# Rebalancing of semaphore waits and DMA queues: gate, value, conv, output-projection and FFN-down phases, with row loads moved to the GpSimd queue

A Trainium2 kernel in raw Bass, reviewed for correctness before it was run.

## The reference

~~~python
import jax, jax.numpy as jnp
from jax import lax
import numpy as np
D_MODEL = 2048
BATCH = 1
SEQ = 512
DEPTH = 1
W_CONV = D_MODEL // 2
CONV_GROUPS = 8
W_MLSTM = D_MODEL - W_CONV
N_HEADS_M = 4
HEAD_DIM_M = W_MLSTM // N_HEADS_M
CONV_WIDTH = 3
CHUNK = 64
D_FF = 5632
LN_EPS = 1e-5
HEAD_NORM_EPS = 1e-6
N_IN = 3 * W_CONV + 4 * W_MLSTM + 2 * N_HEADS_M
kernel_name = "hybrid_shortconv_mlstm_convffn_deepnorm"
def causal_dwconv(u, w, b=None):
    s = u.shape[1]
    up = jnp.pad(u, ((0, 0), (CONV_WIDTH - 1, 0), (0, 0)))
    y = w[0] * up[:, 0:s]
    for j in range(1, CONV_WIDTH):
        y = y + w[j] * up[:, j:j + s]
    return y if b is None else y + b
def layer_norm(x, g, b):
    xf = x.astype(jnp.float32)
    mu = jnp.mean(xf, axis=-1, keepdims=True)
    var = jnp.mean(jnp.square(xf - mu), axis=-1, keepdims=True)
    y = (xf - mu) * lax.rsqrt(var + LN_EPS) * g.astype(jnp.float32) + b.astype(jnp.float32)
    return y.astype(x.dtype)
def head_layer_norm(h, g):
    mu = jnp.mean(h, axis=-1, keepdims=True)
    var = jnp.mean(jnp.square(h - mu), axis=-1, keepdims=True)
    return (h - mu) * lax.rsqrt(var + HEAD_NORM_EPS) * g.astype(jnp.float32)
def mlstm_chunkwise(q, k, v, i_pre, f_pre):
    f32 = jnp.float32
    bsz, s, nh, dh = q.shape
    nc = s // CHUNK
    def to_chunks(t):
        return t.astype(f32).reshape(bsz, nc, CHUNK, nh, dh).transpose(1, 0, 3, 2, 4)
    def gate_chunks(t):
        return t.astype(f32).reshape(bsz, nc, CHUNK, nh).transpose(1, 0, 3, 2)
    qc = to_chunks(q) * (dh ** -0.5)
    kc = to_chunks(k)
    vc = to_chunks(v)
    ic = gate_chunks(i_pre)
    lfc = gate_chunks(jax.nn.log_sigmoid(f_pre.astype(f32)))
    causal = jnp.tril(jnp.ones((CHUNK, CHUNK), dtype=bool))
    def step(carry, xs):
        c_state, n_state, m_state = carry
        qb, kb, vb, ib, lfb = xs
        bcum = jnp.cumsum(lfb, axis=-1)
        g_tot = bcum[..., -1]
        log_d = bcum[..., :, None] - bcum[..., None, :] + ib[..., None, :]
        log_d = jnp.where(causal, log_d, -jnp.inf)
        inter_log = bcum + m_state[..., None]
        m_t = jnp.maximum(inter_log, jnp.max(log_d, axis=-1))
        d_w = jnp.exp(log_d - m_t[..., None])
        scores = jnp.einsum('bhtd,bhsd->bhts', qb, kb) * d_w
        inter_w = jnp.exp(inter_log - m_t)
        num = (jnp.einsum('bhts,bhse->bhte', scores, vb)
               + inter_w[..., None] * jnp.einsum('bhtd,bhde->bhte', qb, c_state))
        den = jnp.sum(scores, axis=-1) + inter_w * jnp.einsum('bhtd,bhd->bht', qb, n_state)
        h = num / jnp.maximum(jnp.abs(den), jnp.exp(-m_t))[..., None]
        w_log = g_tot[..., None] - bcum + ib
        m_new = jnp.maximum(g_tot + m_state, jnp.max(w_log, axis=-1))
        w = jnp.exp(w_log - m_new[..., None])
        decay = jnp.exp(g_tot + m_state - m_new)
        c_new = decay[..., None, None] * c_state + jnp.einsum('bhs,bhsd,bhse->bhde', w, kb, vb)
        n_new = decay[..., None] * n_state + jnp.einsum('bhs,bhsd->bhd', w, kb)
        return (c_new, n_new, m_new), h
    init = (jnp.zeros((bsz, nh, dh, dh), f32),
            jnp.zeros((bsz, nh, dh), f32),
            jnp.zeros((bsz, nh), f32))
    _, h = lax.scan(step, init, (qc, kc, vc, ic, lfc))
    return h.transpose(1, 0, 3, 2, 4).reshape(bsz, s, nh, dh)
def hybrid_mixer(x, w_in, b_gates, w_sc_conv, mh_gain, w_out):
    bsz, s, _ = x.shape
    proj = jnp.einsum('bsd,dn->bsn', x, w_in)
    splits = [W_CONV, 2 * W_CONV, 3 * W_CONV,
              3 * W_CONV + W_MLSTM, 3 * W_CONV + 2 * W_MLSTM,
              3 * W_CONV + 3 * W_MLSTM, 3 * W_CONV + 4 * W_MLSTM]
    c_b, c_c, c_h, q, k, v, o, gates = jnp.split(proj, splits, axis=-1)
    y_conv = c_b * causal_dwconv(c_c * c_h, w_sc_conv)
    gates = gates + b_gates
    i_pre, f_pre = gates[..., :N_HEADS_M], gates[..., N_HEADS_M:]
    hd = (bsz, s, N_HEADS_M, HEAD_DIM_M)
    h = mlstm_chunkwise(q.reshape(hd), k.reshape(hd), v.reshape(hd), i_pre, f_pre)
    h = head_layer_norm(h, mh_gain.reshape(N_HEADS_M, HEAD_DIM_M))
    h = jax.nn.sigmoid(o.astype(jnp.float32)).reshape(hd) * h
    y_mlstm = h.reshape(bsz, s, W_MLSTM).astype(x.dtype)
    y = jnp.concatenate([y_conv, y_mlstm], axis=-1)
    return jnp.einsum('bsd,de->bse', y, w_out)
def conv_ffn(x, w_up, w_ffn_conv, b_ffn_conv, w_down):
    hid = jnp.einsum('bsd,df->bsf', x, w_up)
    hid = causal_dwconv(hid, w_ffn_conv, b_ffn_conv)
    val, gate = hid[..., :D_FF], hid[..., D_FF:]
    return jnp.einsum('bsf,fd->bsd', jax.nn.silu(gate) * val, w_down)
def setup_inputs(seed: int = 0) -> dict:
    key = jax.random.key(seed)
    ks = jax.random.split(key, 16)
    beta = (8 * DEPTH) ** -0.25
    nrm = jax.random.normal
    x = nrm(ks[0], (BATCH, SEQ, D_MODEL), jnp.float32)
    col_scale = jnp.ones((N_IN,), jnp.float32)
    col_scale = col_scale.at[2 * W_CONV:3 * W_CONV].set(beta)
    col_scale = col_scale.at[3 * W_CONV + 2 * W_MLSTM:3 * W_CONV + 3 * W_MLSTM].set(beta)
    w_in = nrm(ks[1], (DEPTH, D_MODEL, N_IN), jnp.float32) * (D_MODEL ** -0.5) * col_scale
    b_i = 0.1 * nrm(ks[2], (DEPTH, N_HEADS_M), jnp.float32)
    b_f = jnp.linspace(3.0, 6.0, N_HEADS_M, dtype=jnp.float32) + 0.1 * nrm(ks[3], (DEPTH, N_HEADS_M), jnp.float32)
    b_gates = jnp.concatenate([b_i, b_f], axis=-1)
    w_sc_conv = nrm(ks[4], (DEPTH, CONV_WIDTH, W_CONV), jnp.float32) * (CONV_WIDTH ** -0.5)
    mh_gain = 1.0 + 0.02 * nrm(ks[5], (DEPTH, W_MLSTM), jnp.float32)
    w_out = nrm(ks[6], (DEPTH, D_MODEL, D_MODEL), jnp.float32) * (D_MODEL ** -0.5) * beta
    ln1_g = 1.0 + 0.02 * nrm(ks[7], (DEPTH, D_MODEL), jnp.float32)
    ln1_b = 0.02 * nrm(ks[8], (DEPTH, D_MODEL), jnp.float32)
    w_up = nrm(ks[9], (DEPTH, D_MODEL, 2 * D_FF), jnp.float32) * (D_MODEL ** -0.5)
    w_ffn_conv = nrm(ks[10], (DEPTH, CONV_WIDTH, 2 * D_FF), jnp.float32) * (CONV_WIDTH ** -0.5)
    b_ffn_conv = 0.02 * nrm(ks[11], (DEPTH, 2 * D_FF), jnp.float32)
    w_down = nrm(ks[12], (DEPTH, D_FF, D_MODEL), jnp.float32) * (D_FF ** -0.5) * beta
    ln2_g = 1.0 + 0.02 * nrm(ks[13], (DEPTH, D_MODEL), jnp.float32)
    ln2_b = 0.02 * nrm(ks[14], (DEPTH, D_MODEL), jnp.float32)
    return {"x": x, "w_in": w_in, "b_gates": b_gates, "w_sc_conv": w_sc_conv,
            "mh_gain": mh_gain, "w_out": w_out, "ln1_g": ln1_g, "ln1_b": ln1_b,
            "w_up": w_up, "w_ffn_conv": w_ffn_conv, "b_ffn_conv": b_ffn_conv,
            "w_down": w_down, "ln2_g": ln2_g, "ln2_b": ln2_b}
def reference(x, w_in, b_gates, w_sc_conv, mh_gain, w_out, ln1_g, ln1_b,
              w_up, w_ffn_conv, b_ffn_conv, w_down, ln2_g, ln2_b):
    alpha = (2 * DEPTH) ** 0.25
    for l in range(DEPTH):
        mix = hybrid_mixer(x, w_in[l], b_gates[l], w_sc_conv[l], mh_gain[l], w_out[l])
        x = layer_norm(alpha * x + mix, ln1_g[l], ln1_b[l])
        ff = conv_ffn(x, w_up[l], w_ffn_conv[l], b_ffn_conv[l], w_down[l])
        x = layer_norm(alpha * x + ff, ln2_g[l], ln2_b[l])
    return x
_drawn_inputs = setup_inputs
def setup_inputs(seed=0):
    import zlib
    import numpy as np
    out = dict(_drawn_inputs(seed))
    spreads = {}
    factors = {'mh_gain': 21.367,
     'ln1_g': 2.709,
     'ln1_b': 2.721,
     'b_ffn_conv': 6.774,
     'ln2_g': 7.7,
     'ln2_b': 7.74}
    for name, (base, spread) in spreads.items():
        noise = np.random.default_rng([zlib.crc32(name.encode()), seed]).standard_normal(out[name].shape)
        drawn = base * np.exp(spread * noise) if base else spread * noise
        out[name] = __import__('jax').numpy.asarray(drawn.astype(out[name].dtype))
    for name, factor in factors.items():
        out[name] = (out[name] * factor).astype(out[name].dtype)
    return out
~~~

## The kernel before

This version passed the check below.

Parts that the change does not touch are left out, as marked.

~~~python
from contextlib import ExitStack
import concourse.bass as bass
from concourse import mybir
F32 = mybir.dt.float32
F32R = mybir.dt.float32r
ALU = mybir.AluOpType
ACT = mybir.ActivationFunctionType
P = 128
SEQ, D, W_CONV, W_ML, D_FF = 512, 2048, 1024, 1024, 5632
HEADS = 4
HD = W_ML // HEADS
TW = 2048
KD = D // P
NS = SEQ // P
ALPHA = 2.0 ** 0.25
LN_EPS, HEAD_EPS = 1e-5, 1e-6
Q_SCALE = float(HD) ** -0.5
RAW, SPLIT = 3, 2
FCH = 4
GROUPS = D_FF // P // FCH
BODY = 3 * FCH
MIX = [("gates",)]
# ... lines 23 to 26 left out
N_MIX = len(MIX)
N_OUT = 2 * KD
# ... lines 29 to 31 left out
CONV_PEELED = 2
CONV_LOOP0 = CONV0 + 3 * CONV_PEELED
CONV_TURNS = (W_CONV // P - CONV_PEELED) // 2
assert CONV_LOOP0 % RAW == 0 and FF0 % RAW == 2 and BODY % 6 == 0
LAST_QK = {MIX.index(("qk", h, 3)): h for h in range(HEADS)}
B_O, B_S, B_V = 0, 2, 4
SC_AT = [0, 512, 896, 1152]
SC_W = [SEQ - P * j for j in range(NS)]
SC_ALL = sum(SC_W)
Y_CONV = 4096
G_X0, G_X1, G_T1, G_T2 = Y_CONV, Y_CONV + 768, Y_CONV + 1536, Y_CONV + 2048
HN_AT = Y_CONV + 1792
SC_BUF = Y_CONV + 4096 - SC_ALL
def build(nc, x_t, x_rows, w_mix, w_out, w_up, w_down, b_gates, conv_w, gain, ln1_cols, ffn_conv,
          ln1_rows, ln2_rows, ident_in, head_rows_in, causal_in, out):
    ctx = ExitStack()
    with ctx:
        def sb(name, shape, dt=F32, scope=ctx):
            return scope.enter_context(nc.sbuf_tensor(name, shape, dt))
        def sem(name):
            return ctx.enter_context(nc.semaphore(name))
# ... lines 53 to 92 left out
        ps = ctx.enter_context(nc.psum_tensor("ps", [P, 8, 512], F32))
# ... lines 94 to 115 left out
        scores_done, p_raw, p_h, p_l = sem("scores_done"), sem("p_raw"), sem("p_h"), sem("p_l")
        pv_done, norm_step, head_read = sem("pv_done"), sem("norm_step"), sem("head_read")
        head_var, head_std, y_ready = sem("head_var"), sem("head_std"), sem("y_ready")
        y_turned, ym_h, ym_l = sem("y_turned"), sem("ym_h"), sem("ym_l")
        conv_c, conv_u, conv_step, conv_y = sem("conv_c"), sem("conv_u"), sem("conv_step"), sem("conv_y")
        yc_h, yc_l = sem("yc_h"), sem("yc_l")
        z_ready, ln_step, ln_var, ln_std, zn_ready = sem("z_ready"), sem("ln_step"), sem("ln_var"), sem("ln_std"), sem("zn_ready")
        x1_turned, x1_full_s, x1_h, x1_l = sem("x1_turned"), sem("x1_full_s"), sem("x1_h"), sem("x1_l")
        rstd_step = sem("rstd_step")
        pool_step, res_ready = sem("pool_step"), sem("res_ready")
        ff_step, ff_conv, silu_done, prod_ready = sem("ff_step"), sem("ff_conv"), sem("silu_done"), sem("prod_ready")
        h_h, h_l, down_done, added = sem("h_h"), sem("h_l"), sem("down_done"), sem("added")
        gained, out_ready, stored = sem("gained"), sem("out_ready"), sem("stored")
        block = ctx.enter_context(nc.Block())
        def conv_terms(eng, dst, src, pars, step, count):
            eng.tensor_scalar(dst[:, :], src[:, :], pars[2], pars[3], ALU.mult, ALU.add).then_inc(step, 1)
            for lag in (1, 2):
                eng.wait_ge(step, count + lag)
                last = eng.scalar_tensor_tensor(dst[:, lag:SEQ], src[:, 0:SEQ - lag], pars[2 - lag],
                                                dst[:, lag:SEQ], ALU.mult, ALU.add)
                if lag == 1:
                    last.then_inc(step, 1)
            return last
        @block.sync
        def _(sp):
            def load(src, n, s):
                if not (isinstance(n, int) and n < RAW):
                    sp.wait_ge(tile_lo, n - RAW + 1)
                sp.dma_start(raw[:, s % RAW, :], src).then_inc(raw_in[s % RAW], 16)
            def load_x(i):
                sp.dma_start(x_raw[:, 4 * i:4 * i + 4, :], x_t[4 * i:4 * i + 4].rearrange("k p t -> p k t")
# ... lines 147 to 150 left out
            for dst, src in ((ident[:, :], ident_in), (causal[:, :], causal_in), (bg[:, :], b_gates),
                             (head_rows[:, :, :], head_rows_in), (cw[:, :, :], conv_w), (gain_c[:, :], gain),
                             (ln1_c[:, :, :], ln1_cols), (fc[:, :], ffn_conv)):
                sp.dma_start(dst, src).then_inc(consts_in, 16)
            load_x(2)
            load_x(3)
            for n in range(1, CONV_LOOP0):
                load(w_mix[n], n, n)
            with sp.Fori(0, CONV_TURNS) as i:
                for j in range(6):
                    load(w_mix[bass.ds(i * 6 + (CONV_LOOP0 + j), 1)].rearrange("o p n -> (o p) n"),
                         i * 6 + (CONV_LOOP0 + j), CONV_LOOP0 + j)
            for i in range(N_OUT):
                k = i % KD
                r = W_CONV + k * P if k < 8 else (k - 8) * P
                load(w_out[r:r + P, :], OUT0 + i, OUT0 + i)
                if i == 5:
                    sp.wait_ge(y_turned, 8)
                    sp.dma_start(rows[:, 0:2, :], x_rows[0:2].rearrange("c p n -> p c n")).then_inc(res_in[0], 16)
                if i == KD:
                    sp.wait_ge(yc_l, 8)
                    sp.dma_start(rows[:, 2:4, :], x_rows[2:4].rearrange("c p n -> p c n")).then_inc(res_in[1], 16)
            load(w_up[0], FF0, FF0)
            sp.wait_ge(tile_done, FF0)
            for r in range(2):
                sp.dma_start(ln_rows[:, r, :], ln1_rows[r].partition_broadcast(P)).then_inc(ln1_in, 16)
            def group(i, last):
                for j in range(7 if last else 8):
                    src = w_up[8 * i + 1 + j] if last else w_up[bass.ds(i * 8 + (1 + j), 1)].rearrange("o p n -> (o p) n")
                    load(src, i * BODY + (FF0 + 1 + j), j)
                for j in range(4):
                    at = (7 if last else 8) + j
                    src = w_down[4 * i + j] if last else w_down[bass.ds(i * 4 + j, 1)].rearrange("o p n -> (o p) n")
                    load(src, i * BODY + (FF0 + 1 + at), at)
            with sp.Fori(0, GROUPS - 1) as i:
                group(i, False)
            group(GROUPS - 1, True)
            sp.wait_ge(res_ready, NS)
            for r in range(2):
                sp.dma_start(ln_rows[:, r, :], ln2_rows[r].partition_broadcast(P)).then_inc(ln2_in, 16)
            for c in range(NS):
                sp.wait_ge(out_ready, c + 1)
                sp.dma_start(out[c * P:(c + 1) * P, :], rows[:, c, :]).then_inc(stored, 16)
            sp.wait_ge(stored, 16 * NS)
        @block.gpsimd
        def _(pool):
            pool.memset(v_hi[:, :, :, HD:HD + 2].bitcast(F32), 1.0).then_inc(pads, 1)
            pool.memset(uc[:, 0:2], 0.0).then_inc(pads, 1)
            pool.memset(v_lo[:, :, :, HD:HD + 2].bitcast(F32), 0.0).then_inc(pads, 1)
            pool.memset(eps[:, 0:1], HEAD_EPS).then_inc(pads, 1)
            pool.memset(eps[:, 1:2], LN_EPS).then_inc(pads, 1)
            pool.wait_ge(ln1_in, 32)
            pool.tensor_scalar(ln_rows[:, :, :], ln_rows[:, :, :], ALPHA, None, ALU.mult).then_inc(pool_step, 1)
            for k in range(KD):
                pool.wait_ge(x1_h, k + 1)
                pool.tensor_tensor(act_lo[:, :, k, :], x1_full[:, k % 4, :].rearrange("p (a t) -> p a t", a=2),
                                   act_hi[:, :, k, :].bitcast(F32), ALU.subtract).then_inc(x1_l, 1)
            pool.wait_ge(x1_turned, KD)
            pool.wait_ge(pool_step, 1)
            for c in range(NS):
                pool.tensor_tensor(rows[:, c, :], rows[:, c, :], ln_rows[:, 0, :], ALU.mult).then_inc(pool_step, 1)
                pool.wait_ge(pool_step, c + 2)
                pool.tensor_tensor(rows[:, c, :], rows[:, c, :], ln_rows[:, 1, :], ALU.add).then_inc(res_ready, 1)
            for c in range(NS):
                pool.wait_ge(gained, c + 1)
                pool.tensor_tensor(rows[:, c, :], rows[:, c, :], ln_rows[:, 1, :], ALU.add).then_inc(out_ready, 1)
        @block.scalar
        def _(act):
            def split(n, s, third):
                act.wait_ge(raw_in[s % RAW], third * 16 + 16)
                if not (isinstance(n, int) and n < SPLIT):
                    act.wait_ge(tile_done, n - SPLIT + 1)
                act.activation(w_hi[:, s % SPLIT, :], raw[:, s % RAW, :], ACT.Copy).then_inc(tile_hi, 1)
            def split_x(k):
# ... lines 225 to 228 left out
            def mix_work(n):
# ... lines 230 to 239 left out
                if kind[0] == "v" and kind[2] == 3:
                    act.wait_ge(tile_done, n + 1)
                    if kind[1]:
                        act.wait_ge(pv_done, 2 * NS * kind[1])
# ... lines 244 to 246 left out
                if kind[0] == "o" and kind[2] == 3:
                    act.wait_ge(tile_done, n + 1)
                    for c in range(NS):
                        act.activation(y_ml[:, c, kind[1] * 512:kind[1] * 512 + 512], ps[:, B_O + c, :],
                                       ACT.Sigmoid).then_inc(o_sig, 1)
                if kind[0] == "qk":
                    act.wait_ge(tile_done, n + 1)
                    act.wait_ge(scores_done, NS * kind[1]) if kind[1] else None
                    act.activation(qk_hi[:, kind[2], :], ps[:, B_V + kind[2], :], ACT.Copy).then_inc(qk_h, 1)
                if h is not None:
                    act.wait_ge(decay_arg, h + 1)
# ... lines 258 to 264 left out
                if n - 2 in LAST_QK:
                    act.wait_ge(head_var, LAST_QK[n - 2] + 1)
                    act.activation(std[:, :], mv[:, :, 1], ACT.Sqrt, bias=eps[:, 0:1]).then_inc(head_std, 1)
            def conv_work(chunk, part):
                if part == 0:
                    act.wait_ge(tile_done, chunk * 3 + (CONV0 + 1))
                    if not isinstance(chunk, int) or chunk > 0:
                        act.wait_ge(conv_u, chunk)
                    act.activation(ux[:, :], ps[:, B_V, :], ACT.Copy).then_inc(conv_c, 1)
            def turn_y(m):
                act.wait_ge(y_turned, m + 1)
                act.activation(ym_hi[:, m, :], ps[:, m % 4, :], ACT.Copy, scale=gain_c[:, m:m + 1]).then_inc(ym_h, 1)
            act.wait_ge(x_in[0], 16)
# ... lines 278 to 282 left out
            split(1, 1, 0)
            act.wait_ge(consts_in, 16 * 8)
            act.wait_ge(pads, 5)
            for n in range(CONV_LOOP0):
# ... lines 287 to 306 left out
            for i in range(N_OUT):
# ... lines 308 to 311 left out
                if i < 8:
                    act.wait_ge(tile_done, OUT0)
                    act.wait_ge(conv_y, 8)
                    act.activation(act_hi[:, :, i, :], y_cv[:, i, :].rearrange("p (a t) -> p a t", a=2),
                                   ACT.Copy).then_inc(yc_h, 1)
# ... lines 317 to 321 left out
            def hidden(i, pair):
                act.wait_ge(ff_conv, i * 8 + (2 * pair + 2))
                act.activation(f_silu[:, :], f_gate[:, :], ACT.Silu).then_inc(silu_done, 1)
                act.wait_ge(prod_ready, i * 4 + (pair + 1))
                act.activation(h_hi[:, pair, :], f_prod[:, :], ACT.Copy).then_inc(h_h, 1)
            def group(i, last):
                for j in range(BODY - last):
# ... lines 329 to 340 left out
        def _(dve):
            def split(n, s):
                dve.wait_ge(tile_hi, n + 1)
                dve.tensor_tensor(w_lo[:, s % SPLIT, :], raw[:, s % RAW, :], w_hi[:, s % SPLIT, :].bitcast(F32),
# ... lines 345 to 355 left out
            def gates_a():
                dve.wait_ge(consts_in, 16 * 8)
                dve.wait_ge(tile_done, 1)
                dve.tensor_scalar(g_t1, ps[0:HEADS, 0, :], bg[:, 0:1], None, ALU.add).then_inc(gate_dve, 1)
                dve.tensor_copy(g_t2, ps[32:32 + HEADS, 0, :]).then_inc(gate_dve, 1)
                dve.memset(g_x0[:, 0:256], 0.0)
                dve.memset(g_x1[:, 0:256], 0.0).then_inc(gate_dve, 1)
                dve.wait_ge(gate_dve, 2)
                dve.tensor_scalar(g_t2, g_t2, bg[:, 1:2], None, ALU.add).then_inc(gate_dve, 1)
                dve.wait_ge(gate_dve, 4)
                dve.scalar_tensor_tensor(g_x1[:, 256:768], g_t2, -1.0, g_t2, ALU.mult, ALU.max).then_inc(gate_dve, 1)
            def gates_b():
                dve.wait_ge(gate_act, 2)
# ... lines 369 to 376 left out
            def norm_heads(h):
# ... lines 378 to 388 left out
                for c in range(NS):
                    dve.tensor_scalar(hn[:, c, :], ps[:, c, 0:HD], den[:, 3, c:c + 1], None,
                                      ALU.mult).then_inc(head_read, 1)
                for c in range(NS):
                    dve.wait_ge(head_read, NS * h + c + 1)
# ... lines 394 to 401 left out
                for c in range(NS):
                    dve.tensor_scalar(hn[:, c, :], hn[:, c, :], mv[:, c, 0:1], rstd[:, c:c + 1], ALU.subtract,
                                      ALU.mult).then_inc(norm_step, 1)
                for c in range(NS):
                    dve.wait_ge(norm_step, t + 10 + c)
                    dve.wait_ge(o_sig, NS * (h // 2 + 1))
                    y = y_ml[:, c, h * HD:(h + 1) * HD]
                    dve.tensor_tensor(y, y, hn[:, c, :], ALU.mult).then_inc(y_ready, 1)
            def mix_work(n):
                kind = MIX[n]
                if n - 1 in LAST_QK:
                    h = LAST_QK[n - 1]
                    dve.wait_ge(decay_ready, h + 1)
                    for j in range(NS):
                        dve.wait_ge(scores_done, NS * h + j + 1)
                        s = sc[:, SC_AT[j]:SC_AT[j] + SC_W[j]]
                        dve.scalar_tensor_tensor(s, ps[:, B_S + j % 2, 0:SC_W[j]], Q_SCALE, s, ALU.mult,
                                                 ALU.mult).then_inc(p_raw, 1)
                if n == 0:
                    gates_a()
                if kind[0] == "v" and kind[2] == 3:
                    for c in range(NS):
                        dve.wait_ge(vp_hi, NS * kind[1] + c + 1)
                        dve.tensor_tensor(v_lo[:, c, :, 0:HD], ps[:, B_V + c, :].rearrange("p (h e) -> p h e", h=2),
                                          v_hi[:, c, :, 0:HD].bitcast(F32), ALU.subtract).then_inc(vp_lo, 1)
                if n == 6:
                    dve.wait_ge(gate_turned, 1)
                    dve.tensor_copy(gate_cols[:, :, :, :], ps[:, B_V, 0:32].rearrange("p (a c h) -> p a c h", a=2, c=NS)
                                    ).then_inc(gate_cols_ready, 1)
                    dve.wait_ge(gate_cols_ready, 1)
                if kind[0] == "qk":
                    dve.wait_ge(qk_h, 4 * kind[1] + kind[2] + 1)
                    dve.tensor_tensor(qk_lo[:, kind[2], :], ps[:, B_V + kind[2], :],
                                      qk_hi[:, kind[2], :].bitcast(F32), ALU.subtract).then_inc(qk_l, 1)
                h = LAST_QK.get(n)
                if h is not None:
                    dve.wait_ge(g_spread, h + 1)
                    if h:
# ... lines 440 to 444 left out
            def mix_work_b(n):
# ... lines 446 to 455 left out
                if n == 5:
                    dve.wait_ge(gate_dve, 27)
                    dve.tensor_tensor(g_t2, g_t2, g_x1[:, 256:768], ALU.add).then_inc(gate_dve, 1)
                    dve.wait_ge(gate_act, 3)
                    dve.sem_inc(gates_ready, 1)
# ... lines 461 to 470 left out
                if n - 2 in LAST_QK:
                    norm_heads(LAST_QK[n - 2])
            def conv_work(chunk, part):
                if part == 1:
                    dve.wait_ge(tile_done, chunk * 3 + (CONV0 + 2))
                    dve.wait_ge(conv_c, chunk + 1)
                    dve.tensor_tensor(uc[:, 2:2 + SEQ], ps[:, B_V + 1, :], ux[:, :], ALU.mult).then_inc(conv_u, 1)
                    dve.wait_ge(conv_u, chunk + 1)
                    w = cw[:, chunk, :] if isinstance(chunk, int) else cw[:, bass.ds(chunk, 1), :].rearrange("p o w -> p (o w)")
                    dve.tensor_scalar(ut[:, :], uc[:, 2:2 + SEQ], w[:, 2:3], None, ALU.mult).then_inc(conv_step, 1)
                    for lag in (1, 2):
                        dve.wait_ge(conv_step, chunk * 3 + lag)
                        dve.scalar_tensor_tensor(ut[:, :], uc[:, 2 - lag:2 - lag + SEQ], w[:, 2 - lag:3 - lag], ut[:, :],
                                                 ALU.mult, ALU.add).then_inc(conv_step, 1)
                if part == 2:
                    dve.wait_ge(tile_done, chunk * 3 + (CONV0 + 3))
                    dve.wait_ge(conv_step, chunk * 3 + 3)
                    y = y_cv[:, chunk, :] if isinstance(chunk, int) else \
                        y_cv[:, bass.ds(chunk, 1), :].rearrange("p o t -> p (o t)")
                    dve.tensor_tensor(y, ps[:, B_V + 2, :], ut[:, :], ALU.mult).then_inc(conv_y, 1)
            def turn_y(m):
                dve.wait_ge(ym_h, m + 1)
                dve.scalar_tensor_tensor(ym_lo[:, m, :], ps[:, m % 4, :], gain_c[:, m:m + 1],
                                         ym_hi[:, m, :].bitcast(F32), ALU.mult, ALU.subtract).then_inc(ym_l, 1)
            dve.wait_ge(x_in[0], 16)
            for k in range(4):
# ... lines 497 to 501 left out
            for n in range(CONV_LOOP0):
# ... lines 503 to 506 left out
                if n >= CONV0:
                    if n == CONV0:
                        dve.wait_ge(pads, 3)
                    conv_work(*MIX[n][1:])
                if n == CONV_LOOP0 - 2:
                    for m in range(4):
                        turn_y(m)
                if n == CONV_LOOP0 - 1:
                    for m in range(4, 8):
                        turn_y(m)
            with dve.Fori(0, CONV_TURNS) as i:
                for j in range(6):
                    split(i * 6 + (CONV_LOOP0 + j + 2), CONV_LOOP0 + j + 2)
                    conv_work(i * 2 + (CONV_PEELED + j // 3), j % 3)
            def ln_stats(c):
                for q in range(4):
                    dve.bn_stats(bstat[:, c, q, :], rows[:, c, 512 * q:512 * q + 512]).then_inc(ln_step, 1)
                dve.wait_ge(ln_step, 4 * (c + 1))
                last = dve.bn_aggr(mv[:, c, :], bstat[:, c, :, :].rearrange("p a b -> p (a b)"))
                if c % 2:
                    last.then_inc(ln_var, 1)
            def ln_norm(c):
                if c % 2 == 0:
                    dve.wait_ge(ln_std, c // 2 + 1)
                    dve.reciprocal(rstd[:, c:c + 2], std[:, c:c + 2]).then_inc(rstd_step, 1)
                    dve.wait_ge(rstd_step, c // 2 + 1)
                dve.tensor_scalar(rows[:, c, :], rows[:, c, :], mv[:, c, 0:1], rstd[:, c:c + 1], ALU.subtract,
                                  ALU.mult).then_inc(zn_ready, 1)
            for i in range(N_OUT):
                n = OUT0 + i + 2
                if i < N_OUT - 1:
                    split(n, n)
                if i < 8:
                    dve.wait_ge(yc_h, i + 1)
                    dve.tensor_tensor(act_lo[:, :, i, :], y_cv[:, i, :].rearrange("p (a t) -> p a t", a=2),
                                      act_hi[:, :, i, :].bitcast(F32), ALU.subtract).then_inc(yc_l, 1)
                if i % KD == KD - 1:
                    half = i // KD
                    dve.wait_ge(tile_done, OUT0 + i + 1)
                    dve.wait_ge(res_in[half], 16)
                    for b in range(8):
                        x = rows[:, 2 * half + b // 4, 512 * (b % 4):512 * (b % 4) + 512]
                        dve.scalar_tensor_tensor(x, x, ALPHA, ps[:, b, :], ALU.mult, ALU.add).then_inc(z_ready, 1)
                if i in (KD, KD + 1):
                    dve.wait_ge(z_ready, 8)
                    ln_stats(i - KD)
                if i in (KD + 2, KD + 3):
                    ln_norm(i - KD - 2)
            dve.wait_ge(z_ready, 16)
            ln_stats(2)
            ln_stats(3)
            ln_norm(2)
            ln_norm(3)
            split(FF0 + 1, FF0 + 1)
            for k in range(KD):
# ... lines 562 to 564 left out
                dve.tensor_scalar(x1_full[:, k % 4, :], ps[:, 2 + k % 6, :], ln1_c[:, 0, k:k + 1],
                                  ln1_c[:, 1, k:k + 1], ALU.mult, ALU.add).then_inc(x1_full_s, 1)
            def up_work(i, t, static):
                dst = f_gate if t % 2 else f_val
# ... lines 569 to 581 left out
            def hidden(i, pair):
                dve.wait_ge(silu_done, i * 4 + (pair + 1))
                dve.wait_ge(ff_conv, i * 8 + (2 * pair + 1))
                if not (isinstance(i, int) and i == 0 and pair == 0):
                    dve.wait_ge(h_h, i * 4 + pair)
                dve.tensor_tensor(f_prod[:, :], f_silu[:, :], f_val[:, :], ALU.mult).then_inc(prod_ready, 1)
                dve.wait_ge(prod_ready, i * 4 + (pair + 1))
                dve.wait_ge(h_h, i * 4 + (pair + 1))
                dve.tensor_tensor(h_lo[:, pair, :], f_prod[:, :], h_hi[:, pair, :].bitcast(F32),
                                  ALU.subtract).then_inc(h_l, 1)
            def group(i, last):
                for j in range(BODY - last):
                    up = j + 1 if j < 7 else 0
                    is_up = j < (7 if last else 8)
                    if is_up:
                        dve.wait_ge(tile_done, i * BODY + (FF0 + 2 + j))
                        up_work(i if j < 7 else i + 1, up, last)
                    if is_up and not (last and j >= BODY - 3):
                        split(i * BODY + (FF0 + 3 + j), j + 2)
                    if j < 7 and j % 2 == 0:
                        hidden(i, j // 2)
                    if not is_up:
                        q = j - (7 if last else 8)
                        for c in range(NS):
                            if c < NS - 1:
                                dve.wait_ge(down_done, i * 12 + (3 * q + c + 1))
                            else:
                                dve.wait_ge(tile_done, i * BODY + (FF0 + 2 + j))
                            x = rows[:, c, 512 * q:512 * q + 512]
                            dve.tensor_tensor(x, x, ps[:, B_V + c, :], ALU.add).then_inc(added, 1)
                            if last:
                                dve.wait_ge(added, i * 16 + 4 * q + c + 1)
                                dve.bn_stats(bstat[:, c, q, :], x).then_inc(ln_step, 1)
                        if not (last and j >= BODY - 3):
                            split(i * BODY + (FF0 + 3 + j), j + 2)
            dve.wait_ge(tile_done, FF0 + 1)
            up_work(0, 0, True)
            split(FF0 + 2, FF0 + 2)
            dve.wait_ge(res_ready, NS)
            with dve.Fori(0, GROUPS - 1) as i:
                group(i, False)
            group(GROUPS - 1, True)
            dve.wait_ge(ln2_in, 32)
            for c in range(NS):
                dve.wait_ge(ln_step, 16 + 13 + c)
                dve.bn_aggr(mv[:, c, :], bstat[:, c, :, :].rearrange("p a b -> p (a b)")).then_inc(ln_var, 1)
            for c in range(NS):
# ... lines 629 to 631 left out
                dve.tensor_scalar(rows[:, c, :], rows[:, c, :], mv[:, c, 0:1], rstd[:, c:c + 1], ALU.subtract,
                                  ALU.mult).then_inc(zn_ready, 1)
                dve.wait_ge(zn_ready, NS + c + 1)
                dve.tensor_tensor(rows[:, c, :], rows[:, c, :], ln_rows[:, 0, :], ALU.mult).then_inc(gained, 1)
        @block.tensor
        def _(pe):
            def mm3(dst, a, b, first, last):
                pe.matmul(dst, a[0], b[0], start=first, stop=False)
                pe.matmul(dst, a[0], b[1], start=False, stop=False)
                return pe.matmul(dst, a[1], b[0], start=False, stop=last)
            def w_tile(s, lo, hi):
                return w_hi[:, s % SPLIT, lo:hi], w_lo[:, s % SPLIT, lo:hi]
            def acts(k):
# ... lines 645 to 648 left out
            def bank(b):
                return ps[:, b, :].rearrange("p (a t) -> p a t", a=2)
            def by_features(n, s, b):
                pe.wait_ge(tile_lo, n + 1)
                for k in range(KD):
                    if isinstance(n, int) and n == 0:
                        pe.wait_ge(x_lo, k + 1)
                    last = mm3(bank(b), w_tile(s, P * k, P * k + P), acts(k), k == 0, k == KD - 1)
                last.then_inc(tile_done, 1)
            def by_positions(n, b, q):
                pe.wait_ge(tile_lo, n + 1)
                for kk in range(4):
                    k = 4 * q + kk
                    for c in range(NS):
                        last = mm3(ps[:, b + c, :], acts_block(k, c), w_tile(n, 512 * kk, 512 * kk + 512),
                                   k == 0, k == KD - 1)
                last.then_inc(tile_done, 1)
            def spread_g(h):
                if h == 0:
                    pe.wait_ge(o_sig, NS)
                else:
                    pe.wait_ge(head_read, NS * h)
                    pe.wait_ge(o_sig, NS * (h // 2 + 1))
                pe.matmul(ps[:, B_S, :], head_rows[:, h, :], g_x1[:, 256:768], start=True, stop=True).then_inc(g_spread, 1)
            def scores(h):
                pe.wait_ge(qk_l, 4 * (h + 1))
                pe.wait_ge(decay_arg, h + 1)
                for j in range(NS):
# ... lines 677 to 684 left out
            def values(h):
# ... lines 686 to 689 left out
                else:
                    pe.wait_ge(head_read, NS * h)
                for c in range(NS):
                    for j in range(c + 1):
                        at = SC_AT[j] + P * (c - j)
                        last = mm3(ps[:, c, 0:HD + 2], (p_hi[:, at:at + P], p_lo[:, at:at + P]),
                                   (v_hi[:, j, h % 2, :], v_lo[:, j, h % 2, :]), j == 0, j == c)
                    last.then_inc(pv_done, 1)
            def turn_gates():
                pe.wait_ge(gates_ready, 1)
                pe.wait_ge(vp_lo, NS)
                for a, src in enumerate((g_t1, g_t2)):
                    for c in range(NS):
                        at = (a * NS + c) * HEADS
                        last = pe.transpose(ps[:, B_V, at:at + HEADS], src[:, P * c:P * c + P], ident[0:HEADS, 0:HEADS])
                last.then_inc(gate_turned, 1)
            def turn_y(m):
                pe.wait_ge(y_ready, 4 * (m // 2 + 1))
                if m < 4:
                    pe.wait_ge(head_read, NS * HEADS)
                    pe.wait_ge(p_l, HEADS)
                else:
                    pe.wait_ge(ym_l, m - 3)
                for c in range(NS):
                    last = pe.transpose(ps[:, m % 4, P * c:P * c + P], y_ml[:, c, P * m:P * m + P], ident[:, :])
                last.then_inc(y_turned, 1)
            def conv_tile(n, s, chunk, part):
                if isinstance(chunk, int) and chunk == 0:
                    pe.wait_ge(qk_l, 16)
                else:
                    pe.wait_ge((conv_c, conv_u, conv_y)[part], chunk)
                by_features(n, s, B_V + part)
            pe.wait_ge(consts_in, 16 * 8)
            for n in range(CONV_LOOP0):
                kind = MIX[n]
                if kind[0] == "gates":
                    by_features(n, n, 0)
                elif kind[0] == "v":
                    if kind[1] and kind[2] == 0:
                        pe.wait_ge(qk_l, 8 * kind[1])
                    by_positions(n, B_V, kind[2])
                elif kind[0] == "o":
                    if kind[2] == 0:
                        if kind[1] == 0:
                            pe.wait_ge(gate_dve, 2)
                        else:
                            pe.wait_ge(head_read, 2 * NS * kind[1])
                    by_positions(n, B_O, kind[2])
                elif kind[0] == "qk":
                    _, h, j = kind
                    if h % 2 == 0:
                        pe.wait_ge(vp_lo, NS * (h // 2 + 1))
                        pe.wait_ge(gate_cols_ready, 1)
                    else:
                        pe.wait_ge(qk_l, 4 * (h - 1) + j + 1)
                    by_features(n, n, B_V + j)
                else:
                    conv_tile(n, n, kind[1], kind[2])
                if n == 5:
                    turn_gates()
                if n in LAST_QK:
                    spread_g(LAST_QK[n])
                if n - 1 in LAST_QK:
                    scores(LAST_QK[n - 1])
                if n - 2 in LAST_QK:
                    values(LAST_QK[n - 2])
                if n == CONV_LOOP0 - 2:
                    for m in range(4):
                        turn_y(m)
                if n == CONV_LOOP0 - 1:
                    for m in range(4, 8):
                        turn_y(m)
            with pe.Fori(0, CONV_TURNS) as i:
                for j in range(6):
                    conv_tile(i * 6 + (CONV_LOOP0 + j), CONV_LOOP0 + j, i * 2 + (CONV_PEELED + j // 3), j % 3)
            for i in range(N_OUT):
                n, half, k = OUT0 + i, i // KD, i % KD
                pe.wait_ge(tile_lo, n + 1)
                if i == 0:
                    pe.wait_ge(conv_y, 8)
                    pe.wait_ge(ym_l, 8)
                if 8 <= i < KD:
                    pe.wait_ge(yc_l, k - 7)
                for b in range(8):
                    if i == KD:
                        pe.wait_ge(z_ready, b + 1)
                    c = 2 * half + b // 4
                    y = (ym_hi[:, k, P * c:P * c + P], ym_lo[:, k, P * c:P * c + P]) if k < 8 else acts_block(k - 8, c)
                    last = mm3(ps[:, b, :], y, w_tile(n, 512 * (b % 4), 512 * (b % 4) + 512), k == 0, k == KD - 1)
                last.then_inc(tile_done, 1)
            pe.wait_ge(zn_ready, NS)
            for k in range(KD + 6):
                if k < KD:
                    if k >= 6:
                        pe.wait_ge(x1_full_s, k - 5)
                    for c in range(NS):
                        last = pe.transpose(ps[:, 2 + k % 6, P * c:P * c + P], rows[:, c, P * k:P * k + P], ident[:, :])
                    last.then_inc(x1_turned, 1)
                if k >= 6:
                    kk = k - 6
                    if kk == 0:
                        pe.wait_ge(tile_lo, FF0 + 1)
                    pe.wait_ge(x1_l, kk + 1)
                    last = mm3(bank(0), w_tile(FF0, P * kk, P * kk + P), acts(kk), kk == 0, kk == KD - 1)
            last.then_inc(tile_done, 1)
            def group(i, last_group):
                for j in range(BODY - last_group):
                    n = i * BODY + (FF0 + 1 + j)
                    if j < (7 if last_group else 8):
                        t = (j + 1) % 8
                        if not (isinstance(i, int) and i == 0 and j == 0):
                            pe.wait_ge(ff_conv, i * 8 + j)
                        by_features(n, FF0 + 1 + j, t % 2)
                        continue
                    q = j - (7 if last_group else 8)
                    pe.wait_ge(tile_lo, n + 1)
                    if q == 0:
                        pe.wait_ge(h_l, i * 4 + 4)
                    for c in range(NS):
                        if q or last_group:
                            pe.wait_ge(added, i * 16 + (4 * (q - 1) + c + 1))
                        else:
                            pe.wait_ge(added, i * 16 + c)
                        for f in range(FCH):
                            last = mm3(ps[:, B_V + c, :], (h_hi[:, f, P * c:P * c + P], h_lo[:, f, P * c:P * c + P]),
                                       w_tile(FF0 + 1 + j, 512 * f, 512 * f + 512), f == 0, f == FCH - 1)
                        last.then_inc(down_done if c < NS - 1 else tile_done, 1)
            with pe.Fori(0, GROUPS - 1) as i:
                group(i, False)
            group(GROUPS - 1, True)
_SHAPES = [("x_t", (KD, P, SEQ)), ("x_rows", (NS, P, D)), ("w_mix", (N_MIX, P, TW)), ("w_out", (D, D)),
           ("w_up", (2 * D_FF // P, P, TW)), ("w_down", (D_FF // P, P, TW)), ("b_gates", (HEADS, 2)),
           ("conv_w", (P, 8, 3)), ("gain", (P, 8)), ("ln1_cols", (P, 2, KD)), ("ffn_conv", (P, 2 * D_FF // P * 4)),
           ("ln1_rows", (2, D)), ("ln2_rows", (2, D)), ("ident_in", (P, P)), ("head_rows_in", (HEADS, HEADS, P)),
           ("causal_in", (P, P))]
def kernel(**inputs):
# ... lines 826 to 876 left out
    for name, shape in _SHAPES:
        given[name] = np.ascontiguousarray(arrays[name])
        assert given[name].shape == shape, name
        args.append(nc.dram_tensor(name, shape, F32, kind="ExternalInput").ap())
    out = nc.dram_tensor("out", (SEQ, D), F32, kind="ExternalOutput").ap()
# ... lines 882 to 885 left out
~~~

## The change

The change removes stalls from a hand-synchronised mixer and FFN kernel. Residual rows and LN1 rows are loaded from the GpSimd queue instead of the sync queue. Whole-phase waits on the tensor engine become per-bank waits for the V tiles, the first conv tiles and the first output-projection tile. The FFN down projection gets a `down_free` counter preloaded with four credits, the last group starts on three hidden chunks before the fourth is ready, and some vector-engine splits move relative to the conv and residual work.

~~~diff
--- before.py
+++ after.py
@@ -123,9 +123,9 @@
         x1_turned, x1_full_s, x1_h, x1_l = sem("x1_turned"), sem("x1_full_s"), sem("x1_h"), sem("x1_l")
         rstd_step = sem("rstd_step")
         pool_step, res_ready = sem("pool_step"), sem("res_ready")
         ff_step, ff_conv, silu_done, prod_ready = sem("ff_step"), sem("ff_conv"), sem("silu_done"), sem("prod_ready")
-        h_h, h_l, down_done, added = sem("h_h"), sem("h_l"), sem("down_done"), sem("added")
+        h_h, h_l, down_done, down_free = sem("h_h"), sem("h_l"), sem("down_done"), sem("down_free")
         gained, out_ready, stored = sem("gained"), sem("out_ready"), sem("stored")
         block = ctx.enter_context(nc.Block())
         def conv_terms(eng, dst, src, pars, step, count):
             eng.tensor_scalar(dst[:, :], src[:, :], pars[2], pars[3], ALU.mult, ALU.add).then_inc(step, 1)
@@ -163,18 +163,9 @@
             for i in range(N_OUT):
                 k = i % KD
                 r = W_CONV + k * P if k < 8 else (k - 8) * P
                 load(w_out[r:r + P, :], OUT0 + i, OUT0 + i)
-                if i == 5:
-                    sp.wait_ge(y_turned, 8)
-                    sp.dma_start(rows[:, 0:2, :], x_rows[0:2].rearrange("c p n -> p c n")).then_inc(res_in[0], 16)
-                if i == KD:
-                    sp.wait_ge(yc_l, 8)
-                    sp.dma_start(rows[:, 2:4, :], x_rows[2:4].rearrange("c p n -> p c n")).then_inc(res_in[1], 16)
             load(w_up[0], FF0, FF0)
-            sp.wait_ge(tile_done, FF0)
-            for r in range(2):
-                sp.dma_start(ln_rows[:, r, :], ln1_rows[r].partition_broadcast(P)).then_inc(ln1_in, 16)
             def group(i, last):
                 for j in range(7 if last else 8):
                     src = w_up[8 * i + 1 + j] if last else w_up[bass.ds(i * 8 + (1 + j), 1)].rearrange("o p n -> (o p) n")
                     load(src, i * BODY + (FF0 + 1 + j), j)
@@ -198,14 +189,21 @@
             pool.memset(uc[:, 0:2], 0.0).then_inc(pads, 1)
             pool.memset(v_lo[:, :, :, HD:HD + 2].bitcast(F32), 0.0).then_inc(pads, 1)
             pool.memset(eps[:, 0:1], HEAD_EPS).then_inc(pads, 1)
             pool.memset(eps[:, 1:2], LN_EPS).then_inc(pads, 1)
-            pool.wait_ge(ln1_in, 32)
-            pool.tensor_scalar(ln_rows[:, :, :], ln_rows[:, :, :], ALPHA, None, ALU.mult).then_inc(pool_step, 1)
+            pool.wait_ge(y_turned, 8)
+            pool.dma_start(rows[:, 0:2, :], x_rows[0:2].rearrange("c p n -> p c n")).then_inc(res_in[0], 16)
+            pool.wait_ge(yc_l, 8)
+            pool.dma_start(rows[:, 2:4, :], x_rows[2:4].rearrange("c p n -> p c n")).then_inc(res_in[1], 16)
+            pool.wait_ge(tile_done, FF0)
+            for r in range(2):
+                pool.dma_start(ln_rows[:, r, :], ln1_rows[r].partition_broadcast(P)).then_inc(ln1_in, 16)
             for k in range(KD):
                 pool.wait_ge(x1_h, k + 1)
                 pool.tensor_tensor(act_lo[:, :, k, :], x1_full[:, k % 4, :].rearrange("p (a t) -> p a t", a=2),
                                    act_hi[:, :, k, :].bitcast(F32), ALU.subtract).then_inc(x1_l, 1)
+            pool.wait_ge(ln1_in, 32)
+            pool.tensor_scalar(ln_rows[:, :, :], ln_rows[:, :, :], ALPHA, None, ALU.mult).then_inc(pool_step, 1)
             pool.wait_ge(x1_turned, KD)
             pool.wait_ge(pool_step, 1)
             for c in range(NS):
                 pool.tensor_tensor(rows[:, c, :], rows[:, c, :], ln_rows[:, 0, :], ALU.mult).then_inc(pool_step, 1)
@@ -423,9 +421,9 @@
                     for c in range(NS):
                         dve.wait_ge(vp_hi, NS * kind[1] + c + 1)
                         dve.tensor_tensor(v_lo[:, c, :, 0:HD], ps[:, B_V + c, :].rearrange("p (h e) -> p h e", h=2),
                                           v_hi[:, c, :, 0:HD].bitcast(F32), ALU.subtract).then_inc(vp_lo, 1)
-                if n == 6:
+                if n == 7:
                     dve.wait_ge(gate_turned, 1)
                     dve.tensor_copy(gate_cols[:, :, :, :], ps[:, B_V, 0:32].rearrange("p (a c h) -> p a c h", a=2, c=NS)
                                     ).then_inc(gate_cols_ready, 1)
                     dve.wait_ge(gate_cols_ready, 1)
@@ -515,10 +513,13 @@
                     for m in range(4, 8):
                         turn_y(m)
             with dve.Fori(0, CONV_TURNS) as i:
                 for j in range(6):
-                    split(i * 6 + (CONV_LOOP0 + j + 2), CONV_LOOP0 + j + 2)
+                    if j % 3 == 1:
+                        split(i * 6 + (CONV_LOOP0 + j + 2), CONV_LOOP0 + j + 2)
                     conv_work(i * 2 + (CONV_PEELED + j // 3), j % 3)
+                    if j % 3 != 1:
+                        split(i * 6 + (CONV_LOOP0 + j + 2), CONV_LOOP0 + j + 2)
             def ln_stats(c):
                 for q in range(4):
                     dve.bn_stats(bstat[:, c, q, :], rows[:, c, 512 * q:512 * q + 512]).then_inc(ln_step, 1)
                 dve.wait_ge(ln_step, 4 * (c + 1))
@@ -533,9 +534,9 @@
                 dve.tensor_scalar(rows[:, c, :], rows[:, c, :], mv[:, c, 0:1], rstd[:, c:c + 1], ALU.subtract,
                                   ALU.mult).then_inc(zn_ready, 1)
             for i in range(N_OUT):
                 n = OUT0 + i + 2
-                if i < N_OUT - 1:
+                if i < N_OUT - 1 and i != KD - 1:
                     split(n, n)
                 if i < 8:
                     dve.wait_ge(yc_h, i + 1)
                     dve.tensor_tensor(act_lo[:, :, i, :], y_cv[:, i, :].rearrange("p (a t) -> p a t", a=2),
@@ -546,8 +547,10 @@
                     dve.wait_ge(res_in[half], 16)
                     for b in range(8):
                         x = rows[:, 2 * half + b // 4, 512 * (b % 4):512 * (b % 4) + 512]
                         dve.scalar_tensor_tensor(x, x, ALPHA, ps[:, b, :], ALU.mult, ALU.add).then_inc(z_ready, 1)
+                        if b == 3 and half == 0:
+                            split(n, n)
                 if i in (KD, KD + 1):
                     dve.wait_ge(z_ready, 8)
                     ln_stats(i - KD)
                 if i in (KD + 2, KD + 3):
@@ -607,14 +610,15 @@
                                 dve.wait_ge(down_done, i * 12 + (3 * q + c + 1))
                             else:
                                 dve.wait_ge(tile_done, i * BODY + (FF0 + 2 + j))
                             x = rows[:, c, 512 * q:512 * q + 512]
-                            dve.tensor_tensor(x, x, ps[:, B_V + c, :], ALU.add).then_inc(added, 1)
+                            dve.tensor_tensor(x, x, ps[:, B_V + c, :], ALU.add).then_inc(down_free, 1)
                             if last:
-                                dve.wait_ge(added, i * 16 + 4 * q + c + 1)
+                                dve.wait_ge(down_free, i * 16 + NS + 4 * q + c + 1)
                                 dve.bn_stats(bstat[:, c, q, :], x).then_inc(ln_step, 1)
                         if not (last and j >= BODY - 3):
                             split(i * BODY + (FF0 + 3 + j), j + 2)
+            dve.sem_inc(down_free, NS)
             dve.wait_ge(tile_done, FF0 + 1)
             up_work(0, 0, True)
             split(FF0 + 2, FF0 + 2)
             dve.wait_ge(res_ready, NS)
@@ -654,13 +658,15 @@
                     if isinstance(n, int) and n == 0:
                         pe.wait_ge(x_lo, k + 1)
                     last = mm3(bank(b), w_tile(s, P * k, P * k + P), acts(k), k == 0, k == KD - 1)
                 last.then_inc(tile_done, 1)
-            def by_positions(n, b, q):
+            def by_positions(n, b, q, left=None):
                 pe.wait_ge(tile_lo, n + 1)
                 for kk in range(4):
                     k = 4 * q + kk
                     for c in range(NS):
+                        if left and k == 0:
+                            pe.wait_ge(left[0], left[1] + c)
                         last = mm3(ps[:, b + c, :], acts_block(k, c), w_tile(n, 512 * kk, 512 * kk + 512),
                                    k == 0, k == KD - 1)
                 last.then_inc(tile_done, 1)
             def spread_g(h):
@@ -695,8 +701,9 @@
                         last = mm3(ps[:, c, 0:HD + 2], (p_hi[:, at:at + P], p_lo[:, at:at + P]),
                                    (v_hi[:, j, h % 2, :], v_lo[:, j, h % 2, :]), j == 0, j == c)
                     last.then_inc(pv_done, 1)
             def turn_gates():
+                pe.wait_ge(consts_in, 16 * 8)
                 pe.wait_ge(gates_ready, 1)
                 pe.wait_ge(vp_lo, NS)
                 for a, src in enumerate((g_t1, g_t2)):
                     for c in range(NS):
@@ -714,21 +721,18 @@
                     last = pe.transpose(ps[:, m % 4, P * c:P * c + P], y_ml[:, c, P * m:P * m + P], ident[:, :])
                 last.then_inc(y_turned, 1)
             def conv_tile(n, s, chunk, part):
                 if isinstance(chunk, int) and chunk == 0:
-                    pe.wait_ge(qk_l, 16)
+                    pe.wait_ge(qk_l, 13 + part)
                 else:
                     pe.wait_ge((conv_c, conv_u, conv_y)[part], chunk)
                 by_features(n, s, B_V + part)
-            pe.wait_ge(consts_in, 16 * 8)
             for n in range(CONV_LOOP0):
                 kind = MIX[n]
                 if kind[0] == "gates":
                     by_features(n, n, 0)
                 elif kind[0] == "v":
-                    if kind[1] and kind[2] == 0:
-                        pe.wait_ge(qk_l, 8 * kind[1])
-                    by_positions(n, B_V, kind[2])
+                    by_positions(n, B_V, kind[2], (qk_l, 8 * kind[1] - 3) if kind[1] else None)
                 elif kind[0] == "o":
                     if kind[2] == 0:
                         if kind[1] == 0:
                             pe.wait_ge(gate_dve, 2)
@@ -744,9 +748,9 @@
                         pe.wait_ge(qk_l, 4 * (h - 1) + j + 1)
                     by_features(n, n, B_V + j)
                 else:
                     conv_tile(n, n, kind[1], kind[2])
-                if n == 5:
+                if n == 6:
                     turn_gates()
                 if n in LAST_QK:
                     spread_g(LAST_QK[n])
                 if n - 1 in LAST_QK:
@@ -765,15 +769,16 @@
             for i in range(N_OUT):
                 n, half, k = OUT0 + i, i // KD, i % KD
                 pe.wait_ge(tile_lo, n + 1)
                 if i == 0:
-                    pe.wait_ge(conv_y, 8)
                     pe.wait_ge(ym_l, 8)
                 if 8 <= i < KD:
                     pe.wait_ge(yc_l, k - 7)
                 for b in range(8):
                     if i == KD:
                         pe.wait_ge(z_ready, b + 1)
+                    if i == 0 and b == B_V + 2:
+                        pe.wait_ge(conv_y, 8)
                     c = 2 * half + b // 4
                     y = (ym_hi[:, k, P * c:P * c + P], ym_lo[:, k, P * c:P * c + P]) if k < 8 else acts_block(k - 8, c)
                     last = mm3(ps[:, b, :], y, w_tile(n, 512 * (b % 4), 512 * (b % 4) + 512), k == 0, k == KD - 1)
                 last.then_inc(tile_done, 1)
@@ -803,18 +808,21 @@
                         continue
                     q = j - (7 if last_group else 8)
                     pe.wait_ge(tile_lo, n + 1)
                     if q == 0:
-                        pe.wait_ge(h_l, i * 4 + 4)
-                    for c in range(NS):
-                        if q or last_group:
-                            pe.wait_ge(added, i * 16 + (4 * (q - 1) + c + 1))
-                        else:
-                            pe.wait_ge(added, i * 16 + c)
-                        for f in range(FCH):
-                            last = mm3(ps[:, B_V + c, :], (h_hi[:, f, P * c:P * c + P], h_lo[:, f, P * c:P * c + P]),
-                                       w_tile(FF0 + 1 + j, 512 * f, 512 * f + 512), f == 0, f == FCH - 1)
-                        last.then_inc(down_done if c < NS - 1 else tile_done, 1)
+                        pe.wait_ge(h_l, i * 4 + (3 if last_group else 4))
+                    order = [(c, f) for c in range(NS) for f in range(FCH)]
+                    if last_group and q == 0:
+                        order = [(c, f) for c in range(NS) for f in range(FCH - 1)] + [(c, FCH - 1) for c in range(NS)]
+                    for c, f in order:
+                        if f == 0:
+                            pe.wait_ge(down_free, i * 16 + (4 * q + c + 1))
+                        if f == FCH - 1 and q == 0 and last_group:
+                            pe.wait_ge(h_l, i * 4 + 4)
+                        last = mm3(ps[:, B_V + c, :], (h_hi[:, f, P * c:P * c + P], h_lo[:, f, P * c:P * c + P]),
+                                   w_tile(FF0 + 1 + j, 512 * f, 512 * f + 512), f == 0, f == FCH - 1)
+                        if f == FCH - 1:
+                            last.then_inc(down_done if c < NS - 1 else tile_done, 1)
             with pe.Fori(0, GROUPS - 1) as i:
                 group(i, False)
             group(GROUPS - 1, True)
 _SHAPES = [("x_t", (KD, P, SEQ)), ("x_rows", (NS, P, D)), ("w_mix", (N_MIX, P, TW)), ("w_out", (D, D)),
~~~

## The check

The check is the build for the chip, then a run in the instruction-level simulator with its race detector on. The run must end, and the outputs must be finite and agree with the reference within bounds. The ways it can end:

A. it passes
B. a data race: two accesses to the same memory (SBUF, PSUM or DRAM) that nothing orders, a PSUM bank conflict among them
C. a semaphore race: a wait that different increments can meet, or an increment or clear that is not ordered with a wait and can change what the wait sees
D. deadlock or hang: instructions wait on each other for ever, whether the build finds the cycle, the simulator stops, or the run times out
E. NaN or inf turns up in an output or on the way
F. wrong values: finite, but they differ from the reference by more than the check allows
G. a read of memory that was never written or still holds another tile's data, or an access out of bounds
H. the build refuses the kernel: no space, an operand or instruction that the hardware rules do not allow, or a check of the builder such as low-precision accumulation
I. the chip stops the program with an error

## The review, before the run

Numbering used below: by the tile counts, `CONV0` = 33, `CONV_LOOP0` = 39, `OUT0` = 57, `FF0` = 89. `B_V` = 4, so conv parts 0, 1 and 2 use PSUM banks 4, 5 and 6.

**Least trusted: first output-projection tile, banks 4 to 6.**
Before, `pe.wait_ge(conv_y, 8)` stood ahead of every bank. Now it runs only at `b == B_V + 2`, which is bank 6. The writes at b = 4 and b = 5 need their own proof.

- **Bank 4.** The last reader is ACT's chunk 7 `conv_c` copy. The hidden ACT loop should issue it at turn 54, before its split of tile 57 at turn 55. That split raises `tile_hi` to 58, then DVE's split raises `tile_lo` to 58, which PE awaits. This is ordered.
- **Bank 5.** The last reader is DVE's `uc[:, 2:2 + SEQ], ps[:, B_V + 1, :]` for chunk 7, signalled by `conv_u` = 8.
  - PE's last `conv_u` wait was for 7, before tile 55. Tile 56 waits `conv_y` >= 7, which is chunk 6.
  - Tile 57 waits `tile_lo` >= 58 and `ym_l` >= 8.
  - In the last conv turn (i = 2), the split index is 53 + j, so tile 57 is split at j = 4. Because j % 3 == 1, that split is issued **before** `conv_work(7, 1)`. `tile_lo` = 58 therefore says nothing about the bank 5 read.
  - ACT's split of 57 waits only for `raw_in[0]` and for `tile_done` >= 56.
  - `split(58)` follows `conv_y` = 8, but PE does not wait for `tile_lo` = 59 before b = 5.

The `start` matmul into bank 5 is therefore unordered with the DVE read on all partitions and columns. Tile 56 takes 48 matmuls, so the read will usually have ended in time, but no semaphore says so. The Trainium skill's PSUM page asks for a semaphore guard per bank and quadrant between engines. A happens-before race detector should report this.

**Down projection: safe.**
- Starting from 4 credits, the add of bank c in group i-1, q = 3 brings `down_free` to 16i + c + 1, exactly the wait at q = 0. For q > 0 the wait 16i + 4q + c + 1 matches the previous q.
- The `bn_stats` wait adds `NS` correctly.
- The initial `sem_inc` does not prove that the x1 reads completed, but PE already has that through `x1_l`.
- In the last group, `h_l` >= 4i + 3 covers f = 0..2 and `h_l` >= 4i + 4 precedes f = 3. The four open accumulations lie in four different banks. `down_done` and `tile_done` keep their order and counts.

**DMAs on GpSimd: safe.**
- `rows[:, 0:2]` appears to cover `y_ml` (columns 0..4095), whose last reads are the transposes behind `y_turned` = 8.
- `rows[:, 2:4]` covers `y_cv`, whose last read is behind `yc_l` = 8.
- `ln_rows` still waits `tile_done` >= `FF0`. No cast is involved, and each completion counter keeps its 16 per DMA.
- The scaling now follows the x1 subtractions and still waits for 32. PE tile 89 needs `x1_l`, and Pool gets there after tile 88, so there is no cycle.

**V and first conv tiles: safe.** For pair 1, `qk_l` >= 5 + c matches head 1, part c in bank 4 + c. Conv chunk 0 waits 13 + part, matching head 3. `scores(3)` still waits for all 16.

**Gates: probably safe.** The transposes follow tile 6 and the DVE copy is at n = 7. `gates_ready` comes at DVE n = 5, and QK at tile 9 still waits `gate_cols_ready`. The constants wait precedes the first use of `ident` or `head_rows`. An omitted ACT use of `gate_cols` before n = 7 is the only residual doubt.

**DVE reordering, deadlock: safe.** Work on tile n needs `split(n)`, issued two turns earlier. At i = 15 the moved `split(74)` needs tile 72, already awaited, and PE needs it only for tile 74. No split is lost or repeated.

**Numerics:** the arithmetic is unchanged. Only the matmul interleaving across banks differs.

Chances: A 17%, B 72%, C 3%, D 4%, E 0.5%, F 1%, G 1%, H 1%, I 0.5%.
Forecast: B.

## The result

The version failed with a data race.

~~~text
PsumBankConflict: PSUM bank conflict (core 0): PE WRITE(ps) and the earlier DVE READ(ps) both use PSUM bank 5, partitions 0-31, and nothing orders them: the earlier instruction is DVE instruction #324 and engine PE is only synchronized with DVE instructions through #323. Two engines may not access one 2048-byte PSUM bank within the same 32-partition quadrant at the same time, reads included and whether or not their bytes overlap (here partitions 0-127 on DVE and 0-127 on PE): the bank is one single-ported RAM per partition and the hardware does not arbitrate. On trn2 the NEFF runs to completion and NRT reports TRAINIUM_NC_ERROR_TYPE_PSUM_COLLISION (NRT_EXEC_COMPLETED_WITH_ERR, code 1004), a colliding read can return corrupted data and a colliding Activation or DVE write is mostly dropped; measured for every pairing of a PE write, an Activation read or write and a DVE read or write in one block, clean across quadrants and across banks. Order the two with a semaphore wait, or put them on different banks. (neuron-cc's scheduler fences such pairs, in a pass concourse does not run; Tile serializes the accesses to each PSUM bank.)
Prior Instruction I-1818 : DVE TensorTensor wait:S[conv_c]>=R[DVE_tmp_1815] out=[dt.float32@uc_set+2:[[514, 128], [1, 512]]] in=[dt.float32@ps_set+2560:[[4096, 128], [1, 512]], dt.float32@ux_set:[[512, 128], [1, 512]]] op=AluOpType.mult  update:S[conv_u]++1
Current Instruction I-5347 :  PE Matmult out=[dt.float32@ps_set+2560:[[4096, 128], [1, 512]]] in=[dt.float32r@w_hi_set+2560:[[4096, 128], [1, 512]], dt.float32r@ym_hi_set+128:[[4096, 128], [1, 128]]] start_tensor_calc=True stop_tensor_calc=False tile_size=(128, 128) tile_position=(0, 0) 
~~~

## The repair

A later version passed the same check. Against the failing version:

~~~diff
--- before.py
+++ after.py
@@ -770,20 +770,20 @@
                 n, half, k = OUT0 + i, i // KD, i % KD
                 pe.wait_ge(tile_lo, n + 1)
                 if i == 0:
                     pe.wait_ge(ym_l, 8)
                 if 8 <= i < KD:
                     pe.wait_ge(yc_l, k - 7)
                 for b in range(8):
                     if i == KD:
                         pe.wait_ge(z_ready, b + 1)
-                    if i == 0 and b == B_V + 2:
-                        pe.wait_ge(conv_y, 8)
+                    if i == 0 and 0 <= b - B_V < 3:
+                        pe.wait_ge((conv_c, conv_u, conv_y)[b - B_V], 8)
                     c = 2 * half + b // 4
                     y = (ym_hi[:, k, P * c:P * c + P], ym_lo[:, k, P * c:P * c + P]) if k < 8 else acts_block(k - 8, c)
                     last = mm3(ps[:, b, :], y, w_tile(n, 512 * (b % 4), 512 * (b % 4) + 512), k == 0, k == KD - 1)
                 last.then_inc(tile_done, 1)
             pe.wait_ge(zn_ready, NS)
             for k in range(KD + 6):
                 if k < KD:
                     if k >= 6:
                         pe.wait_ge(x1_full_s, k - 5)
~~~

## Why

**The fault.** The change removed `pe.wait_ge(conv_y, 8)` from the `if i == 0:` block and put it back only under `if i == 0 and b == B_V + 2:`. With `B_V` = 4 that is bank 6. The old wait stood ahead of all eight banks. It covered the last conv reads of banks 4 and 5 as well as bank 6, because DVE reaches the eighth `conv_y` increment only after the eighth `conv_u`, which itself waited for the eighth `conv_c`. After the change, PE writes banks 4 and 5 before it meets that wait.

**Placing the message.** The PE instruction writes `ps_set+2560`, which is 5 × 512, so bank 5. It reads `ym_hi_set+128`, so k = 0 and c = 1. It reads `w_hi_set+2560`, which is slot 1, column block 1. In the output loop this is i = 0, b = 5; the second half, i = 16, would have c = 3 at that bank. The DVE instruction is `dve.tensor_tensor(uc[:, 2:2 + SEQ], ps[:, B_V + 1, :], ux[:, :], ALU.mult).then_inc(conv_u, 1)`, from the Fori body.

**The count.** The lines that fill `MIX` are left out; one gates tile, 8 V, 8 O and 16 QK tiles, as the loops use them, give `CONV0` = 33, so `CONV_LOOP0` = 39 and `OUT0` = 57. `CONV_TURNS` is 3. In the last trip, i = 2, DVE splits tile 53 + j and works on chunk 6 + j // 3. At j = 4 the test `j % 3 == 1` holds, so DVE issues `split(57)` and then `conv_work(7, 1)`, which begins with the bank 5 read.

PE's waits before tile 57's matmul on bank 5 give it no more than this:
- `tile_lo` >= 58 comes from `split(57)`, the DVE instruction just before the read. This matches "only synchronized with DVE instructions through #323" against instruction #324.
- `ym_l` >= 8 is raised before the conv loop.
- The last `conv_u` wait, for tile 55, asks for 7, and the last `conv_y` wait, for tile 56, also asks for 7. Both are met by chunk 6.

Nothing orders chunk 7's read of bank 5 before the write, so the detector reports a bank conflict.

**The repair.** `if i == 0 and 0 <= b - B_V < 3:` with `pe.wait_ge((conv_c, conv_u, conv_y)[b - B_V], 8)` gives each of the three banks its own wait. For bank 5, `conv_u` = 8 is raised by the reading instruction itself on its eighth chunk. This is a real order between the two accesses and not only a silenced check. The `conv_y` wait for bank 6 is the failing version's wait, kept.

The `conv_c` wait for bank 4 is not tied to the message. PE issues bank 4's matmuls before bank 5's and the report names bank 5. This suggests that bank 4 was already ordered through ACT's order of copy and split, but those ACT lines are left out above, so its need is not settled.

**What has nothing to do with it.** The repair touches no other line, and the later version passed. The GpSimd loads, the `down_free` credits, the moved gate transposes and the per-bank V waits therefore stand as written under this check. The moved conv splits did not create the fault: at j = 4 the split preceded the conv work before the change too.

**What is not settled.** The tool calls the DVE read "the earlier instruction". The message does not say whether the two overlapped in simulated time or whether any output value was wrong.

## On a chip

It can do harm: the Trainium skill's page "PSUM — Partial Sum Buffer" says that a TensorE write and a VectorE read on one bank and quadrant at the same time raise `PSUM_COLLISION`, end the run with status 1004 and mostly give the reader wrong data, which here would be the conv product in `uc`. A collision needs the two to overlap in time, and no chip run is shown.

## The review in hindsight

The review named the cause and chose the right letter. The deciding step was to ask what the relocated `conv_y` wait had covered besides bank 6, and then to count the split index in the last conv trip: "In the last conv turn (i = 2), the split index is 53 + j, so tile 57 is split at j = 4." That showed `tile_lo` >= 58 coming from the instruction just ahead of the bank 5 read, and the tool's #323 against #324 bears it out. Closing off the `conv_u` and `conv_y` waits for 7 and ACT's `tile_done` wait left only `ym_l`, which the review lists without saying that it is raised before the conv loop.

One step rests on lines not printed: bank 4 is closed with "This is ordered" after "The hidden ACT loop should issue it at turn 54". The report at bank 5 is consistent with that verdict but does not prove it.

## What to carry to other kernels

When a wait is moved from the head of a loop to the one bank its semaphore names, list every buffer the old wait covered through the producer's program order and the producer's own waits, and find for each a wait that still covers it. A wait on another signal of the same engine helps only if that signal comes after the read: count trips and in-body order, since here it came one instruction too early. Check PSUM by bank: look for a wait on the last access that each other engine makes to it, such as the semaphore that the last reading instruction raises.
